# A change to a kernel

A Trainium2 kernel in raw Bass for eight cores. Each change is traced through the code before it is run; then its result is given, and at the end why.

## The inputs

From the reference program:

~~~python
D_MODEL = 2048
BATCH = 1
SEQ = 8192
DEPTH = 1
HEAD_DIM = 128
N_Q_HEADS = 8
N_KV_HEADS = 2
Q_PER_KV = N_Q_HEADS // N_KV_HEADS
Q_BLOCK = 128
GRID_W = 64
ROPE_THETA = 10000.0
ROPE_PAIRS = HEAD_DIM // 4
GMLP_GROUPS = 4
GMLP_GROUP_DIM = 128
GMLP_WIDTH = GMLP_GROUPS * GMLP_GROUP_DIM
CHUNK = 128
MEM_TOKENS = 256
N_MEM_HEADS = 4
MEM_WIDTH = N_MEM_HEADS * HEAD_DIM
N_BRANCHES = 3
D_FF = 4 * D_MODEL
EPS = 1e-6
ATTN_Q_W = N_Q_HEADS * HEAD_DIM
ATTN_KV_W = N_KV_HEADS * HEAD_DIM
SPLITS = [ATTN_Q_W, ATTN_KV_W, ATTN_KV_W, 2 * GMLP_WIDTH, MEM_WIDTH, N_BRANCHES * D_MODEL]
IN_W = sum(SPLITS)
SPLIT_IDX = list(np.cumsum(SPLITS)[:-1].tolist())
kernel_name = "hybrid_gated_attn_gmlp_memxattn_encoder"
def setup_inputs(seed: int = 0) -> dict:
    key = jax.random.key(seed)
    ks = jax.random.split(key, 24)
    f32 = jnp.float32
    def w(k, shape, fan_in, scale=1.0):
        return jax.random.normal(k, shape, f32) * (scale * fan_in ** -0.5)
    def gain(k, shape):
        return 1.0 + 0.02 * jax.random.normal(k, shape, f32)
    L = DEPTH
    return {
        "x": jax.random.normal(ks[0], (BATCH, SEQ, D_MODEL), f32),
        "mem": jax.random.normal(ks[1], (BATCH, MEM_TOKENS, D_MODEL), f32),
        "norm_mix": gain(ks[2], (L, D_MODEL)),
        "w_in": w(ks[3], (L, D_MODEL, IN_W), D_MODEL),
        "q_norm": gain(ks[4], (L, HEAD_DIM)),
        "k_norm": gain(ks[5], (L, HEAD_DIM)),
        "sgu_norm": gain(ks[6], (L, GMLP_WIDTH)),
        "w_spatial": w(ks[7], (L, GMLP_GROUPS, CHUNK, CHUNK), CHUNK),
        "b_spatial": 1.0 + 0.02 * jax.random.normal(ks[8], (L, GMLP_GROUPS, CHUNK), f32),
        "mem_norm": gain(ks[9], (L, D_MODEL)),
        "w_mem_kv": w(ks[10], (L, D_MODEL, 2 * MEM_WIDTH), D_MODEL),
        "mq_norm": gain(ks[11], (L, HEAD_DIM)),
        "mk_norm": gain(ks[12], (L, HEAD_DIM)),
        "w_attn_o": w(ks[13], (L, ATTN_Q_W, D_MODEL), ATTN_Q_W),
        "w_gmlp_o": w(ks[14], (L, GMLP_WIDTH, D_MODEL), GMLP_WIDTH),
        "w_mem_o": w(ks[15], (L, MEM_WIDTH, D_MODEL), MEM_WIDTH),
        "w_out": w(ks[16], (L, D_MODEL, D_MODEL), D_MODEL, 0.5),
        "norm_ffn": gain(ks[17], (L, D_MODEL)),
        "w_ffn_up": w(ks[18], (L, D_MODEL, D_FF), D_MODEL),
        "w_ffn_down": w(ks[19], (L, D_FF, D_MODEL), D_FF, 0.5),
    }
~~~

## The kernel

This version passes the check below. Parts that the changes do not touch are left out, as marked.

~~~python
import contextlib
import math
import numpy as np
import concourse.bass as bass
import concourse.mybir as mybir
from concourse.bass_utils import run_bass_kernel_spmd
F32 = mybir.dt.float32
BF16 = mybir.dt.bfloat16
AF = mybir.ActivationFunctionType
ALU = mybir.AluOpType
AX = mybir.AxisListType
NCORES = 8
S = 8192
D = 2048
# ... lines 15 to 21 stand in the diff
class Gate:
    def __init__(self, engine):
        self.engine = engine
        self.passed = {}
    def wait_ge(self, sem, value):
        if value > self.passed.get(sem.name, 0):
            self.passed[sem.name] = value
            self.engine.wait_ge(sem, value)
class Steps:
# ... lines 31 to 33 left out
    def up(self):
        self.n += 1
        return self.sem
def build():
    nc = bass.Bass("TRN2", target_bir_lowering=False)
    st = contextlib.ExitStack()
# ... lines 40 to 55 left out
    wkv_d = din("wkv", [128, 16, 512])
    wq_d = din("wq", [128, 16, 1024])
    wqm_d = din("wqm", [128, 16, 512])
    wzu_d = din("wzu", [128, 16, 512])
    wzv_d = din("wzv", [128, 16, 512])
    wp5_d = din("wp5", [16, 128, 4, 2048])
    wout_d = din("wout", [4, 128, 4, 2048])
# ... lines 63 to 71 stand in the diff
        assert off % 4 == 0 and off + n * isz <= ARENA_KB * 1024
        a = arena[:, off // 2: off // 2 + n * isz // 2]
        if dt == F32:
            a = a.bitcast(F32)
        if len(shape) == 2:
            a = a.rearrange("p (a b) -> p a b", b=shape[1])
        elif len(shape) == 3:
            a = a.rearrange("p (a b c) -> p a b c", b=shape[1], c=shape[2])
        return a
    def bank(i, n=1):
        return psum[:, 512 * i:512 * (i + n)]
    def bank16(i):
        return psum[:, 512 * i:512 * (i + 1)].bitcast(BF16)
    sems = {}
    def sg(name):
        if name not in sems:
            sems[name] = st.enter_context(nc.semaphore(name))
        return sems[name]
    def bc(ap, shape):
        return ap.broadcast_to(shape)
# ... lines 92 to 99 left out
    kmT = B(8, [4, 256], BF16)
    vm = B(10, [2, 512], BF16)
    eps_col, w32 = small[:, 0:1], small[:, 2:3]
    g_mix = [gvec[:, c:c + 1] for c in range(16)]
    g_mem = [gvec[:, 16 + c:17 + c] for c in range(16)]
    g_ffn = [gvec[:, 32 + c:33 + c] for c in range(16)]
    g_q, g_k, g_mq, g_mk = (grow[:, i] for i in range(4))
# ... lines 107 to 113 stand in the diff
    attnT = QT
    memoT = B(124, [4, 1024], BF16)
    gmT = B(132, [4, 1024], BF16)
    hid = B(108, [16, 1024], BF16)
    ring = [B(140 + 16 * i, [16, 512], BF16) for i in range(3)]
    kvK = [B(12, [4, 256], F32), B(16, [4, 256], F32)]
    k_sq = B(20, [4, 256], F32)
# ... lines 121 to 132 left out
    r_bc = [B(134, [512], F32), B(136, [512], F32)]
# ... lines 134 to 140 left out
    KVB = [2, 3, 6, 7]
    wq_at = [2 + (12 * c) // 16 for c in range(16)]
    QB = [0, 2, 6]
    qsc = [[B(12, [1024], F32), B(20, [1024], F32), B(28, [1024], F32)],
           [B(16, [1024], F32), B(24, [1024], F32), B(32, [1024], F32)]]
    q_ss, q_sd, q_rs = ([B(132 + 0.5 * k, [8], F32), B(132.25 + 0.5 * k, [8], F32)] for k in range(3))
    qrope = [B(40, [1024], BF16), B(42, [1024], BF16)]
    wqm = B(140, [16, 512], BF16)
# ... lines 149 to 165 stand in the diff
    uT = B(92, [4, 1024], F32)
    memn = B(172, [16, 256], BF16)
    msq = B(180, [16, 256], BF16)
    m_sq, m_qn = B(132, [512], F32), B(134, [512], F32)
    m_ss, m_sd, m_rs = B(136, [4], F32), B(136.25, [4], F32), B(136.5, [4], F32)
    qmn = [B(137, [512], BF16), B(138, [512], BF16)]
    gt1 = [B(196, [512], F32), B(200, [512], F32)]
# ... lines 173 to 185 left out
    acc = [B(56 + 2 * i, [512], F32) for i in range(2)]
    tmpm = [B(60 + 2 * i, [512], F32) for i in range(2)]
    ysrc = [(attnT, 8, 48), (gmT, 4, 56), (memoT, 4, 60)]
# ... lines 189 to 200 left out
    def ring_src(n):
        if n < 16:
            return wp5_d[n]
        if n < 19:
            return wout_d[n - 16]
        g8, i = divmod(n - 19, 8)
        return wup_d[g8 * 4 + i] if i < 4 else wdn_d[g8 * 4 + i - 4]
    NRING = 19 + 32
# ... lines 209 to 214 stand in the diff
        return 16 * (H // 4 + (1 if H % 4 >= 2 else 0))
    def tensor_program(pe):
        w = Gate(pe)
        def mm(out, lhsT, rhs, start, stop):
            return pe.matmul(out, lhsT=lhsT, rhs=rhs, start=start, stop=stop)
        def tr(out, in_):
            return pe.transpose(out=out, in_=in_, identity=ident)
        def kv_mm(T, sub):
            H = 2 * T + sub // 2
            o = (sub % 2) * 128
            w.wait_ge(x_sem(H), x_val(H)) if H >= 2 else None
            w.wait_ge(sg("kv_out"), 4 * (T - 1) + sub + 1)
            for c in range(16):
                i = mm(bank(KVB[sub]), xs[H % 4][:, c, o:o + 128], wkv_g[:, c], c == 0, c == 15)
            i.then_inc(sg("kv_mm"), 1)
        def stat_burst(T, j):
# ... lines 231 to 237 left out
            for k in range(8):
                c = 8 * (j % 2) + k
                jj = c % 4
                i = pe.matmul(psum[32 * jj:32 * jj + 32, o:o + 256], lhsT=ones[:, 0:32], rhs=sqs[j % 2][:, k],
                              start=(c < 4), stop=(c >= 12), tile_position=(0, 32 * jj))
            i.then_inc(sg("burst"), 1)
        def stat_end(T):
            w.wait_ge(sg("stat_cp"), T + 1)
            w.wait_ge(sg("rt_sd"), T)
            if T - 1 >= NT - 2:
                w.wait_ge(sg("rbc_sd"), T - 1 - (NT - 2) + 1)
            for sub in range(4):
                i = mm(psum[:, 512 + sub:513 + sub], sd_bc[:, sub * 128:(sub + 1) * 128], w32, True, True)
            i.then_inc(sg("st4"), 1)
            if T >= NT - 2:
                w.wait_ge(sg("epsq"), T - (NT - 2) + 1)
                mm(bank(1), w32m, sd_bc, True, True).then_inc(sg("stbc"), 1)
        def k_tr(T):
# ... lines 256 to 258 left out
            for sub in range(4):
                for h in range(2):
                    j = sub * 2 + h
                    i = tr(bank16(4 + T % 2)[:, j * 128:(j + 1) * 128], krope[T % 2][:, sub, h * 128:(h + 1) * 128])
            i.then_inc(sg("k_tr"), 1)
        w.wait_ge(sg("const"), 4)
        for hh in range(2):
            for c in range(16):
# ... lines 267 to 269 left out
                for sub in (2 * hh, 2 * hh + 1):
                    i = mm(bank(KVB[sub]), xs[hh][:, c, (sub % 2) * 128:(sub % 2) * 128 + 128], wkv_g[:, c], c == 0, c == 15)
# ... lines 272 to 276 left out
        for T in range(NT):
# ... lines 278 to 293 left out
        def q_mm(tt):
# ... lines 295 to 297 left out
            if tt < 3:
                w.wait_ge(sg("kv_out"), 64)
                w.wait_ge(sg("rbc_sd"), 2)
            else:
                w.wait_ge(sg("q_scl"), tt - 2)
            for half in range(2):
                for c in range(16):
                    i = mm(bank(QB[tt % 3] + half), xs[H % 4][:, c, o:o + 128], wq_g[:, c, half * 512:(half + 1) * 512],
                           c == 0, c == 15)
            i.then_inc(sg("q_mm"), 1)
        def q_tr(tt):
            w.wait_ge(sg("q_rope"), tt + 1)
            w.wait_ge(sg("k_cp"), NT)
            w.wait_ge(sg("q_cp"), tt - 1)
            for h in range(8):
                i = tr(bank16(4 + tt % 2)[:, h * 128:(h + 1) * 128], qrope[tt % 2][:, h * 128:(h + 1) * 128])
            i.then_inc(sg("q_tr"), 1)
        q_mm(0)
        q_mm(1)
        k_tr(NT - 1)
        for tt in range(8):
            if tt + 2 < 8:
# ... lines 320 to 374 stand in the diff
            i.then_inc(sg("p3_mm"), 1)
        def p3_tr(tt):
            w.wait_ge(sg("nh_out"), tt + 1)
            w.wait_ge(sg("qm_cp"), tt - 1)
# ... lines 379 to 398 stand in the diff
            w.wait_ge(sg("nh_ps"), 8)
            for c in range(16):
                i = mm(bank((KMB, VMB)[half][mt]), memn[:, c, mt * 128:(mt + 1) * 128],
                       wmkv[:, c, half * 512:(half + 1) * 512], c == 0, c == 15)
            i.then_inc(sg("mem_proj"), 1)
        def k_mem_tr(mt):
            w.wait_ge(sg("nh_out"), 9 + mt)
            w.wait_ge(sg("qm_cp"), 7 + mt)
# ... lines 407 to 421 stand in the diff
        zu(4)
        p3_tr(7)
        zu(5)
        mem_proj(0, 0)
        zu(6)
        mem_proj(1, 0)
        zu(7)
# ... lines 429 to 432 left out
        def m_scores(u):
            h, qt = u % 4, u // 4
            w.wait_ge(sg("km_cp"), 2)
            w.wait_ge(sg("qm_cp"), 4 * (qt + 1))
            if u == 0:
                w.wait_ge(sg("nh_ps"), 9)
            elif u == 1:
# ... lines 440 to 442 left out
            for mt in range(2):
                i = mm(bank(MSB[u % 2] + mt), kmT[:, h, mt * 128:(mt + 1) * 128], qmT[:, h, qt * 512:(qt + 1) * 512], True, True)
            i.then_inc(sg("m_scores"), 1)
        def m_out(tt):
            qt, o = tt // 4, (tt % 4) * 128
            w.wait_ge(sg("m_exp"), 4 * (qt + 1))
# ... lines 449 to 452 left out
            for h in range(4):
                for mt in range(2):
                    mm(psum[:, 2048 + h * 128:2048 + (h + 1) * 128], pm_[qt * 4 + h][:, mt, o:o + 128],
                       vm[:, mt, h * 128:(h + 1) * 128], mt == 0, mt == 1)
                for mt in range(2):
                    i = mm(psum[:, 2816 + h:2817 + h], pm_[qt * 4 + h][:, mt, o:o + 128], ones[:, 0:1], mt == 0, mt == 1)
            i.then_inc(sg("m_out"), 1)
        def m_tr(tt):
            w.wait_ge(sg("m_on"), tt + 1)
            for h in range(4):
                i = tr(bank16(5)[:, h * 128:(h + 1) * 128], on[tt % 2][:, h * 128:(h + 1) * 128])
            i.then_inc(sg("m_tr"), 1)
        def zv_mm(tt):
            w.wait_ge(sg("d_wzv"), 16)
            w.wait_ge(sg("gelu"), 8 + tt - 1)
            for c in range(16):
                i = mm(bank(tt % 2), hT[:, c, tt * 128:(tt + 1) * 128], wzv[:, c], c == 0, c == 15)
            i.then_inc(sg("zv_mm"), 1)
        def zv_mix(tt):
# ... lines 472 to 476 left out
            for g in range(4):
                i = mm(psum[:, o + g * 128:o + (g + 1) * 128], vn[tt % 2][:, g * 128:(g + 1) * 128],
# ... lines 479 to 506 left out
        def gate(it, br):
            c, t = divmod(it, 2)
            n = 3 * it + br
            w.wait_ge(ring_sem(c), ring_val(c))
            w.wait_ge(sg("gelu"), 16)
            w.wait_ge(sg("sig"), n - 1)
            wv = ring_of(c).rearrange("p a (b c) -> p (a b) c", c=128)
            for k in range(16):
                i = mm(bank(n % 2), wv[:, br * 16 + k], hT[:, k, t * 512:(t + 1) * 512], k == 0, k == 15)
            i.then_inc(sg("gate_mm"), 1)
        def branch(it, br):
# ... lines 518 to 523 stand in the diff
                w.wait_ge(sg("mo_cp"), 4 * (t + 1))
            w.wait_ge(sg("gated"), n - 1)
            wv = ring_of(c).rearrange("p a (b c) -> p (a b) c", c=128)
            for k in range(nk):
                i = mm(bank(2 + n % 2), wv[:, base + k], src[:, k, t * 512:(t + 1) * 512], k == 0, k == nk - 1)
            i.then_inc(sg("br_mm"), 1)
# ... lines 530 to 562 left out
        def ssq(u):
            t, c = divmod(u, 16)
            w.wait_ge(sg("sq2"), u + 1)
            mm(bank(6 + t), ones, sq2[u % 4], c == 0, c == 15).then_inc(sg("ssq"), 1)
        w.wait_ge(sg("merged"), 32)
        for u in range(32):
            t, c = divmod(u, 16)
            cg, cc = divmod(c, 4)
# ... lines 571 to 576 left out
            for k in range(16):
                i = mm(bank(u % 6), wo[:, k, cc * 128:(cc + 1) * 128], mergedT[:, k, t * 512:(t + 1) * 512], k == 0, k == 15)
# ... lines 579 to 583 left out
        def up_block(n, a, j, jj, t):
# ... lines 585 to 589 left out
            for k in range(16):
                i = mm(bank(a % 2), wt[:, k, jj * 128:(jj + 1) * 128], h2T[:, k, t * 512:(t + 1) * 512], k == 0, k == 15)
            i.then_inc(sg("up_mm"), 1)
        def down_block(n, b, cc, t):
# ... lines 594 to 597 left out
            for j in range(16):
                if b % 32 < 2:
                    w.wait_ge(sg("hid"), t * 8 + j + 1 if G == 0 and j < 8 else 32 * G + 2 * j + t + 1)
                i = mm(bank(2 + b % 2), wt[:, j, cc * 128:(cc + 1) * 128], hid[:, j, t * 512:(t + 1) * 512], j == 0, j == 15)
# ... lines 602 to 620 left out
    def scalar_program(act):
        w = Gate(act)
        def ev(out, in_, func, **kw):
            return act.activation(out=out, in_=in_, func=func, **kw)
        def squares(T, j):
# ... lines 626 to 632 left out
            ev(sqs[j % 2], xs[H % 4][:, 8 * (j % 2):8 * (j % 2) + 8], AF.Square).then_inc(sg("sq_act"), 1)
        def stat_copy(T):
# ... lines 635 to 638 left out
            ev(sd_bc, bank(0), AF.Copy).then_inc(sg("stat_cp"), 1)
        def stat_root(T):
            w.wait_ge(sg("st4"), T + 1)
            w.wait_ge(sg("const"), 1)
            ev(sdt[T % 2], psum[:, 512:516], AF.Sqrt, scale=1.0 / D, bias=eps_col).then_inc(sg("rt_sd"), 1)
            if T >= NT - 2:
                o = T - (NT - 2)
                ev(epsq[o], psum[:, 512:516], AF.Copy, scale=EPS / D, bias=EPS * EPS).then_inc(sg("epsq"), 1)
                w.wait_ge(sg("stbc"), o + 1)
                ev(r_bc[o], bank(1), AF.Sqrt, scale=1.0 / D, bias=eps_col).then_inc(sg("rbc_sd"), 1)
        def kv_evac(T, sub):
            r = rtok[T % 2][:, sub:sub + 1]
# ... lines 651 to 657 stand in the diff
            w.wait_ge(sg("k_ss"), 2 * (T - 1) + i + 1)
            ev(k_sq[:, hs], kvK[T % 2][:, hs], AF.Square).then_inc(sg("k_sq"), 1)
        def k_sqrt(T):
            w.wait_ge(sg("k_ss"), 2 * T + 2)
            ev(k_sd, k_ss, AF.Sqrt, scale=1.0 / 128.0, bias=eps_col).then_inc(sg("k_sd"), 1)
        squares(0, 0)
# ... lines 664 to 667 left out
        for T in range(NT):
# ... lines 669 to 687 left out
            if T == 14:
                w.wait_ge(sg("d_grow"), 16)
                for blk, of in ((0, 1), (1, 0), (2, 3), (3, 2)):
                    i = ev(gsw[:, blk * 32:(blk + 1) * 32], g_q[:, of * 32:(of + 1) * 32], AF.Copy)
# ... lines 692 to 695 left out
        def q_sq(tt):
            b = tt % 2
            w.wait_ge(sg("q_mm"), tt + 1)
            w.wait_ge(sg("q_ss"), tt)
            ev(qsc[b][0], bank(QB[tt % 3], 2), AF.Square).then_inc(sg("q_sq"), 1)
        def q_root(tt):
# ... lines 702 to 704 left out
            ev(q_sd[b], q_ss[b], AF.Sqrt, scale=1.0 / 128.0,
               bias=epsq[tt // 4][:, tt % 4:tt % 4 + 1]).then_inc(sg("q_sd"), 1)
        def q_scale(tt):
# ... lines 708 to 710 left out
            for h in range(8):
                o = 512 * QB[tt % 3] + h * 128
                i = ev(qsc[b][1][:, h * 128:(h + 1) * 128], psum[:, o:o + 128], AF.Copy, scale=q_rs[b][:, h:h + 1])
            i.then_inc(sg("q_scl"), 1)
        q_sq(0)
        q_root(0)
        w.wait_ge(sg("krope"), NT)
        q_scale(0)
        for tt in range(7):
            q_sq(tt + 1)
            q_root(tt + 1)
# ... lines 722 to 732 stand in the diff
            else:
                w.wait_ge(sg("mem_proj"), n - 7)
            w.wait_ge(sg("nh_ss"), n)
            ev(m_sq, bank(b), AF.Square).then_inc(sg("nh_sq"), 1)
        def nh_root(n):
            w.wait_ge(sg("nh_ss"), n + 1)
            ev(m_sd, m_ss, AF.Sqrt, scale=1.0 / 128.0, bias=eps_col).then_inc(sg("nh_sd"), 1)
        def gelu_in(gi):
            if gi < 8:
# ... lines 742 to 748 stand in the diff
            w.wait_ge(sg("gelu_in"), gi + 1)
# ... lines 750 to 761 stand in the diff
            for tt in (2 * i, 2 * i + 1):
                nh_sq(tt, 6 + tt % 2)
# ... lines 764 to 772 stand in the diff
        gelu_in(4)
        gelu_sig(4)
        gelu_in(5)
        gelu_sig(5)
        nh_sq(8, KMB[0])
        nh_root(8)
        gelu_in(6)
        gelu_sig(6)
        nh_sq(9, KMB[1])
        nh_root(9)
        gelu_in(7)
        gelu_sig(7)
        for mt in range(2):
            w.wait_ge(sg("mem_proj"), 3 + mt)
            ev(vm[:, mt], bank(VMB[mt]), AF.Copy).then_inc(sg("vm_cp"), 1)
        def m_exp(u):
            w.wait_ge(sg("m_scores"), u + 1)
            ev(pm_[u], bank(MSB[u % 2], 2).rearrange("p (a b) -> p a b", b=512), AF.Exp, scale=SCALE).then_inc(sg("m_exp"), 1)
        def zv_sq(tt):
            w.wait_ge(sg("gelu"), 8 + tt + 1)
            w.wait_ge(sg("v_ss"), tt)
            ev(vsq, vg[tt], AF.Square).then_inc(sg("v_sq"), 1)
        def zv_root(lo, hi):
            w.wait_ge(sg("v_ss"), hi)
            ev(vsd[:, lo:hi], vss[:, lo:hi], AF.Sqrt, scale=1.0 / 512.0, bias=eps_col).then_inc(sg("v_sd"), 1)
        def zv_gelu(tt):
            gelu_in(8 + tt)
            gelu_sig(8 + tt)
# ... lines 801 to 822 left out
        def sigmoid(it, br):
            n = 3 * it + br
            w.wait_ge(sg("gate_mm"), n + 1)
            w.wait_ge(sg("gated"), n - 5)
            ev(gs[it % 2][br], bank(n % 2), AF.Sigmoid).then_inc(sg("sig"), 1)
# ... lines 828 to 832 left out
        for it in range(32):
            for br in range(3):
                if (it, br) != (0, 0):
                    sigmoid(it, br)
        for u in range(32):
# ... lines 838 to 840 left out
            ev(sq2[u % 4], xres[:, c, t * 512:(t + 1) * 512], AF.Square).then_inc(sg("sq2"), 1)
            if u == 18:
                w.wait_ge(sg("ssq"), 16)
                ev(r2a[0], bank(6), AF.Sqrt, scale=1.0 / D, bias=eps_col).then_inc(sg("r2a"), 1)
        w.wait_ge(sg("ssq"), 32)
        ev(r2a[1], bank(7), AF.Sqrt, scale=1.0 / D, bias=eps_col).then_inc(sg("r2a"), 1)
        for a in range(128):
            w.wait_ge(sg("up_mm"), a + 1)
            w.wait_ge(sg("hid"), a - 1)
            ev(rsq[a % 2], bank(a % 2), AF.Relu).then_inc(sg("relu"), 1)
    def vector_program(dve):
        w = Gate(dve)
        step = Steps(sg("dve_step"))
        def tt_(out, in0, in1, op):
            return dve.tensor_tensor(out=out, in0=in0, in1=in1, op=op)
        def own():
            w.wait_ge(step.sem, step.n)
        dve.memset(eps_col, EPS).then_inc(sg("const"), 1)
# ... lines 859 to 864 stand in the diff
            for c in range(4 * q, 4 * q + 4):
                dve.tensor_scalar(out=wkv_g[:, c], in0=wkv_f[q][:, c % 4], scalar1=g_mix[c], scalar2=None,
                                  op0=ALU.mult).then_inc(sg("wkv_g"), 1)
        def square2(T):
            H = 2 * T + 1
            if H < 2:
# ... lines 871 to 876 left out
            tt_(sqs[0], src, src, ALU.mult).then_inc(sg("sq_dve"), 1)
        def stat_recip(T):
            w.wait_ge(sg("rt_sd"), T + 1)
            dve.reciprocal(out=rtok[T % 2], in_=sdt[T % 2]).then_inc(sg("rtok"), 1)
# ... lines 881 to 886 left out
        def k_tab(T, which, f, lo, n):
            if f == 0:
                return bc(trow[T % 2][:, which, :, lo:lo + n].unsqueeze(2), [128, 4, 2, n])
            return bc(tcol[:, which, lo:lo + n].unsqueeze(1).unsqueeze(1), [128, 4, 2, n])
        def k_rope_a(T):
            src = kvK[T % 2]
            w.wait_ge(sg("k_sd"), T + 1)
            dve.reciprocal(out=k_rs, in_=k_sd).then_inc(step.up(), 1)
            own()
            for i in range(2):
                tt_(gh(k_qn[:, 2 * i:2 * i + 2]), gh(src[:, 2 * i:2 * i + 2]),
                    bc(k_rs[:, 4 * i:4 * i + 4].unsqueeze(2), [128, 4, 128]), ALU.mult).then_inc(step.up(), 1)
            own()
            w.wait_ge(sg("d_grow"), 16)
            for i in range(2):
                qn = gh(k_qn[:, 2 * i:2 * i + 2])
                tt_(qn, qn, bc(g_k.unsqueeze(1), [128, 4, 128]), ALU.mult).then_inc(step.up(), 1)
# ... lines 904 to 906 left out
            for r in range(2):
                for f in range(2):
                    lo, of = 64 * f + 32 * r, 64 * f + 32 * (1 - r)
                    tt_(g4(k_b)[:, :, :, lo:lo + 32], g4(k_qn)[:, :, :, of:of + 32], k_tab(T, 1, f, 32 * r, 32),
                        ALU.mult).then_inc(step.up(), 1)
        def k_rope_b(T):
            own()
            for f in range(2):
                q = g4(k_qn)[:, :, :, 64 * f:64 * f + 64]
                tt_(q, q, k_tab(T, 0, f, 0, 64), ALU.mult).then_inc(step.up(), 1)
            own()
            w.wait_ge(sg("k_tr"), T - 1)
            for i in range(2):
                hs = slice(2 * i, 2 * i + 2)
                o = tt_(krope[T % 2][:, hs], k_qn[:, hs], k_b[:, hs], ALU.add)
            o.then_inc(sg("krope"), 1)
        def k_copy(T):
            w.wait_ge(sg("k_tr"), T + 1)
            dve.tensor_copy(out=KT[:, :, T * 512:(T + 1) * 512].rearrange("p h (s j) -> p h s j", j=128),
                            in_=bank16(4 + T % 2).rearrange("p (s h j) -> p h s j", h=2, j=128)).then_inc(sg("k_cp"), 1)
        square2(0)
        stat_recip(0)
        for T in range(NT):
# ... lines 930 to 938 left out
            for c in range(16):
                if wq_at[c] == T:
                    w.wait_ge(sg(f"d_wqf{c % 2}"), 16 * (c // 2 + 1))
                    dve.tensor_scalar(out=wq_g[:, c], in0=wq_f[c % 2][:, 0], scalar1=g_mix[c], scalar2=None,
                                      op0=ALU.mult).then_inc(sg("wq_g"), 1)
            if T > 0:
                k_copy(T - 1)
            if T == 15:
# ... lines 947 to 949 left out
                tt_(tq[0], tq[0], bc(g_q.unsqueeze(1), [128, 8, 128]), ALU.mult).then_inc(step.up(), 1)
                tt_(tq[1], tq[1], bc(gsw.unsqueeze(1), [128, 8, 128]), ALU.mult).then_inc(step.up(), 1)
# ... lines 952 to 954 left out
        def q_sum(tt):
# ... lines 956 to 962 left out
            dve.reciprocal(out=q_rs[b], in_=q_sd[b]).then_inc(sg("q_rs"), 1)
        r5 = lambda ap: ap.rearrange("p (h f r i) -> p h f r i", f=2, r=2, i=32)
        def q_rope(tt):
            b = tt % 2
            qn, b_ = qsc[b][1], qsc[b][2]
            w.wait_ge(sg("q_scl"), tt + 1)
            own()
            for r in range(2):
                tab = bc(tq[1][:, tt].rearrange("p (f r i) -> p f r i", f=2, r=2, i=32)[:, :, r, :].unsqueeze(1), [128, 8, 2, 32])
                tt_(r5(b_)[:, :, :, r, :], r5(qn)[:, :, :, 1 - r, :], tab, ALU.mult).then_inc(step.up(), 1)
            own()
            tt_(heads(qn), heads(qn), bc(tq[0][:, tt].unsqueeze(1), [128, 8, 128]), ALU.mult).then_inc(step.up(), 1)
            own()
            w.wait_ge(sg("q_tr"), tt - 1)
            if tt < 2:
                w.wait_ge(sg("k_tr"), NT - 1 + tt)
            tt_(qrope[b], qn, b_, ALU.add).then_inc(sg("q_rope"), 1)
        def q_copy(tt):
            w.wait_ge(sg("q_tr"), tt + 1)
            dve.tensor_copy(out=QT[:, :, tt * 128:(tt + 1) * 128],
                            in_=bank16(4 + tt % 2).rearrange("p (h j) -> p h j", j=128)).then_inc(sg("q_cp"), 1)
        q_sum(0)
        k_copy(NT - 1)
        for tt in range(8):
            if tt + 1 < 8:
                q_sum(tt + 1)
# ... lines 989 to 997 stand in the diff
            w.wait_ge(sg(f"d_xo{n % 2}"), 16 * (n // 2 + 1))
# ... lines 999 to 1047 stand in the diff
        def nh_apply(n, b, gain, out):
            w.wait_ge(sg("nh_sd"), n + 1)
            dve.reciprocal(out=m_rs, in_=m_sd).then_inc(step.up(), 1)
            own()
            for i in range(2):
                k = tt_(heads(m_qn)[:, 2 * i:2 * i + 2], heads(bank(b))[:, 2 * i:2 * i + 2],
                        bc(m_rs[:, 2 * i:2 * i + 2].unsqueeze(2), [128, 2, 128]), ALU.mult)
# ... lines 1055 to 1059 left out
            for i in range(2):
                k = tt_(heads(out)[:, 2 * i:2 * i + 2], heads(m_qn)[:, 2 * i:2 * i + 2],
                        bc(gain.unsqueeze(1), [128, 2, 128]), ALU.mult)
# ... lines 1063 to 1066 left out
        def p3_copy(tt):
            w.wait_ge(sg("p3_tr"), tt + 1)
            dve.tensor_copy(out=qmT[:, :, tt * 128:(tt + 1) * 128],
                            in_=bank16(3 + tt % 2)[:, 0:512].rearrange("p (h j) -> p h j", j=128)).then_inc(sg("qm_cp"), 1)
        def gelu(gi, out):
            w.wait_ge(sg("gelu_sq"), gi + 1)
            t1 = gt1[gi % 2]
            dve.scalar_tensor_tensor(out=t1, in0=t1, scalar=1.0, in1=bank(gi % 2), op0=ALU.add,
                                     op1=ALU.mult).then_inc(sg("gelu_in"), 1)
            w.wait_ge(sg("gelu_sig"), gi + 1)
            tt_(out, gt2[gi % 2], bank(gi % 2), ALU.mult).then_inc(sg("gelu"), 1)
        def zu_out(i):
            j, t = i // 2, i % 2
            gelu(i, uT[:, j, t * 512:(t + 1) * 512])
        def mem_norm(lo, hi):
            for c in range(lo, hi):
                dve.scalar_tensor_tensor(out=memn[:, c], in0=memT[:, c], scalar=g_mem[c], in1=mrs2, op0=ALU.mult,
                                         op1=ALU.mult).then_inc(sg("memn"), 1)
        def k_mem_copy(mt):
# ... lines 1086 to 1099 stand in the diff
        dve.reciprocal(out=mrs2, in_=mrs).then_inc(step.up(), 1)
        zu_out(4)
        own()
        mem_norm(0, 8)
        p3_copy(7)
        zu_out(5)
        mem_norm(8, 16)
        nh_sum(8)
        nh_apply(8, KMB[0], g_mk, qmn[0])
        zu_out(6)
        nh_sum(9)
        nh_apply(9, KMB[1], g_mk, qmn[1])
        zu_out(7)
        k_mem_copy(0)
        k_mem_copy(1)
        def m_out(tt):
            w.wait_ge(sg("m_out"), tt + 1)
            r = lr[tt % 2]
            dve.reciprocal(out=r, in_=psum[:, 2816:2820]).then_inc(step.up(), 1)
            own()
            w.wait_ge(sg("m_tr"), tt - 1)
            tt_(heads(on[tt % 2]), heads(bank(4)), bc(r.unsqueeze(2), [128, 4, 128]), ALU.mult).then_inc(sg("m_on"), 1)
        def m_copy(tt):
            w.wait_ge(sg("m_tr"), tt + 1)
            dve.tensor_copy(out=memoT[:, :, tt * 128:(tt + 1) * 128],
                            in_=bank16(5)[:, 0:512].rearrange("p (h j) -> p h j", j=128)).then_inc(sg("mo_cp"), 1)
# ... lines 1126 to 1130 left out
        def zv_recip(n, lo, hi):
            w.wait_ge(sg("v_sd"), n)
            dve.reciprocal(out=vrs[:, lo:hi], in_=vsd[:, lo:hi]).then_inc(step.up(), 1)
            own()
        def zv_norm(tt):
            w.wait_ge(sg("mix"), tt - 1)
            w.wait_ge(sg("d_sgu"), 16)
            dve.scalar_tensor_tensor(out=vn[tt % 2], in0=vg[tt], scalar=vrs[:, tt:tt + 1], in1=sgu, op0=ALU.mult,
                                     op1=ALU.mult).then_inc(sg("vn"), 1)
        def zv_mix(tt):
# ... lines 1141 to 1143 left out
            tt_(gtmp, bank(6 + tt % 2), bsp, ALU.add).then_inc(sg("mix_ps"), 1)
            w.wait_ge(sg("mix_ps"), tt + 1)
            tt_(gmT[:, :, tt * 128:(tt + 1) * 128], gtmp.rearrange("p (g i) -> p g i", i=128),
                uT[:, :, tt * 128:(tt + 1) * 128], ALU.mult).then_inc(sg("gm"), 1)
# ... lines 1148 to 1175 left out
        def gated(it, br):
            i2 = it % 2
            n = 3 * it + br
            c, t = divmod(it, 2)
            a, x = acc[i2], tmpm[i2]
# ... lines 1181 to 1184 left out
            if br == 0:
                tt_(a, gs[i2][0], y, ALU.mult).then_inc(sg("gated"), 1)
            else:
                tt_(x, gs[i2][br], y, ALU.mult).then_inc(sg("gated"), 1)
                w.wait_ge(sg("gated"), n + 1)
                if br == 1:
                    tt_(a, a, x, ALU.add).then_inc(step.up(), 1)
                else:
                    tt_(mergedT[:, c, t * 512:(t + 1) * 512], a, x, ALU.add).then_inc(sg("merged"), 1)
# ... lines 1194 to 1226 left out
        def h2_norm(t, c):
            tsl = slice(t * 512, (t + 1) * 512)
            dve.scalar_tensor_tensor(out=h2T[:, c, tsl], in0=xres[:, c, tsl], scalar=g_ffn[c], in1=r2b[t], op0=ALU.mult,
                                     op1=ALU.mult).then_inc(sg("h2"), 1)
        def h2_recip(t):
            w.wait_ge(sg("r2a"), t + 1)
            dve.reciprocal(out=r2b[t], in_=r2a[t]).then_inc(step.up(), 1)
            own()
        for u in range(32):
            t, c = divmod(u, 16)
            tsl = slice(t * 512, (t + 1) * 512)
            w.wait_ge(sg(f"d_xres{c // 4}{t}"), 16)
            w.wait_ge(sg("out_mm"), u + 1)
            tt_(xres[:, c, tsl], xres[:, c, tsl], bank(u % 6), ALU.add).then_inc(sg("xadd"), 1)
# ... lines 1241 to 1249 left out
        def relu_sq(a, j, t):
            w.wait_ge(sg("relu"), a + 1)
            tt_(hid[:, j, t * 512:(t + 1) * 512], rsq[a % 2], rsq[a % 2], ALU.mult).then_inc(sg("hid"), 1)
        def x_down(b, c, t):
            tsl = slice(t * 512, (t + 1) * 512)
            w.wait_ge(sg("down_mm"), b + 1)
            w.wait_ge(sg("xdown"), b - 31)
            tt_(xres[:, c, tsl], xres[:, c, tsl], bank(2 + b % 2), ALU.add).then_inc(sg("xdown"), 1)
# ... lines 1258 to 1273 left out
    def gpsimd_program(pool):
# ... lines 1275 to 1277 left out
        def x_load(H):
            if H >= 4:
                T, half = divmod(H - 4, 2)
# ... lines 1281 to 1285 left out
        def ring_load(n):
# ... lines 1287 to 1289 left out
            elif n == 1:
                w.wait_ge(sg("zv_mm"), 8)
            elif n == 2:
                w.wait_ge(sg("m_out"), 8)
            elif m < OUT0:
# ... lines 1295 to 1299 left out
            elif m < FFN0:
                w.wait_ge(sg("out_mm"), 16 + 4 * (m - OUT0 + 1))
            else:
                G, i = divmod(m - FFN0, 8)
                if i >= 4:
                    w.wait_ge(sg("down_mm"), 32 * G + 8 * (i - 3))
                elif G == 0 and i < 2:
# ... lines 1307 to 1313 left out
        x_load(2)
        x_load(3)
        load(ident, ident_d, sg("d_ident"))
        for H in range(4, 2 * NT):
            x_load(H)
        w.wait_ge(sg("q_mm"), 8)
        load(wqm, wqm_d, sg("d_wqm"))
# ... lines 1321 to 1327 stand in the diff
        w.wait_ge(sg("p3_mm"), 8)
        load(wzv, wzv_d, sg("d_wzv"))
        for n in range(GATE0, OUT0):
            ring_load(n)
        for n in range(OUT0, FFN0):
            ring_load(n)
        w.wait_ge(sg("br_mm"), 96)
# ... lines 1335 to 1353 left out
        for T in range(NT):
# ... lines 1355 to 1385 left out
    block = st.enter_context(nc.Block())
# ... lines 1387 to 1401 left out
    st.close()
# ... lines 1403 to 1420 left out
def _prep_inputs(inputs):
# ... lines 1422 to 1440 left out
    for c in range(16):
        cs = slice(c * 128, (c + 1) * 128)
        for br in range(3):
            wp5[c, :, br * 16:(br + 1) * 16, :] = _chunked(w_in[:, 3072 + br * 2048 + c * 128: 3072 + br * 2048 + (c + 1) * 128], 128)
# ... lines 1445 to 1495 left out
~~~

## The check

Each version is built for the chip and then run in the instruction-level simulator with its race detector on. The run must end, and the outputs must be finite and agree with the reference within bounds. A version can fail by a data race, a semaphore race, a deadlock, NaN or inf, wrong values, a read of memory that it has not written, or a refusal by the build. The simulator fills memory that was never written with NaN and refuses most reads of bytes that still belong to an earlier tile.

## Change 1, to the kernel above

~~~diff
--- before.py
+++ after.py
@@ -15,7 +15,7 @@
 TOK = S // NCORES
 EPS = 1e-6
 SCALE = 128.0 ** -0.5
-ARENA_KB = 206
+ARENA_KB = 206.5
 NT = 16
 C1 = 0.044715
 C2 = 2.0 * math.sqrt(2.0 / math.pi)
@@ -63,9 +63,11 @@
     wup_d = din("wup", [16, 128, 4, 2048])
     wdn_d = din("wdn", [16, 128, 4, 2048])
     outT = nc.dram_tensor("outT", [128, 16, TOK], F32, kind="ExternalOutput").ap()
-    arena = st.enter_context(nc.sbuf_tensor("arena", [128, ARENA_KB * 512], BF16))
+    arena = st.enter_context(nc.sbuf_tensor("arena", [128, int(ARENA_KB * 512)], BF16))
     psum = st.enter_context(nc.psum_tensor("psum", [128, 4096], F32))
     def B(off_kb, shape, dt):
+        if off_kb >= 108:
+            off_kb += 0.5
         isz = 4 if dt == F32 else 2
         n = int(np.prod(shape))
         off = int(off_kb * 1024)
@@ -107,7 +109,7 @@
     hT = B(12, [16, 1024], BF16)
     xres = B(12, [16, 1024], F32)
     KT = B(44, [2, 8192], BF16)
-    V = B(76, [64, 256], BF16)
+    V = B(76, [64, 258], BF16)
     mergedT = B(76, [16, 1024], BF16)
     h2T = B(76, [16, 1024], BF16)
     QT = B(108, [8, 1024], BF16)
@@ -149,17 +151,16 @@
     wzu = B(156, [16, 512], BF16)
     wzv = B(140, [16, 512], BF16)
     xo = [B(124, [2, 512], F32), B(128, [2, 512], F32)]
-    pp = [B(172 + 2 * i, [2, 512], BF16) for i in range(8)]
-    accw = [B(188 + 2 * i, [512], F32) for i in range(2)]
-    lsum = B(196, [512], F32)
-    rl2 = B(198, [512], F32)
-    ones_f = B(200, [128], F32)
-    w32b = B(200.5, [32], BF16)
-    SB2 = [0, 2]
+    GS, NB = 3, 2
+    pp = [B(188 + GS * i, [GS, 512], BF16) for i in range(4)]
+    o_tok = B(172, [64, 128], BF16)
+    o_raw = [B(200 + 2.25 * i, [4, 129], F32) for i in range(2)]
+    o_rec = [B(204.5 + 0.25 * i, [4], F32) for i in range(2)]
     units = [(h, qt) for qt in range(2) for h in range(8)]
     NU = len(units)
-    NP = 32
-    NG = NP * NU
+    NS = 64 * NU
+    NG = -(-NS // GS)
+    OTB = (2, 5)
     qmT = B(188, [4, 1024], BF16)
     wmkv = B(44, [16, 1024], BF16)
     memT = B(76, [16, 256], F32)
@@ -209,6 +210,10 @@
     GATE0, OUT0, FFN0 = 0, 16, 19
     def heads(ap):
         return ap.rearrange("p (h d) -> p h d", d=128)
+    def group(g):
+        return range(GS * g, min(GS * (g + 1), NS))
+    def out_at(j):
+        return 512 * 6 + 129 * j if j < 3 else 512 * 7
     def x_sem(H):
         return sg(f"d_xs{H % 4}")
     def x_val(H):
@@ -320,55 +325,54 @@
                 q_mm(tt + 2)
             if tt >= 1:
                 q_tr(tt - 1)
+        LATE_Q = next(g for g in range(6, 12) if g % NB == NB - 1)
         def scores(g):
-            h, qt = units[g // NP]
-            w.wait_ge(sg("q_cp"), 4 * (qt + 1))
+            if g < NB:
+                w.wait_ge(sg("q_scl"), 8)
+                w.wait_ge(sg("q_cp"), 7)
+            else:
+                w.wait_ge(sg("exp"), g - NB + 1)
+            if g == LATE_Q:
+                q_tr(7)
+                w.wait_ge(sg("q_cp"), 8)
             w.wait_ge(sg("k_cp"), NT)
-            if g < 2:
-                w.wait_ge(sg("q_scl"), 8)
-            else:
-                w.wait_ge(sg("exp"), g - 1)
-            for i in range(2):
-                kt = (g % NP) * 2 + i
-                m = mm(bank(SB2[g % 2] + i), KT[:, h // 4, kt * 128:(kt + 1) * 128], QT[:, h, qt * 512:(qt + 1) * 512], True, True)
+            for i, n in enumerate(group(g)):
+                (h, qt), kt = units[n // 64], n % 64
+                m = mm(bank(GS * (g % NB) + i), KT[:, h // 4, kt * 128:(kt + 1) * 128], QT[:, h, qt * 512:(qt + 1) * 512], True, True)
             m.then_inc(sg("scores"), 1)
-        def part_sum(ui):
-            w.wait_ge(sg("lsum"), ui + 1)
-            mm(bank(6 + ui % 2), ones_f, lsum, True, True).then_inc(sg("part_sum"), 1)
-        for g in range(2):
+        def values(g, u):
+            hk = units[u][0] // 4
+            mine = [(i, n % 64) for i, n in enumerate(group(g)) if n // 64 == u]
+            for j in (3, 0, 1, 2):
+                if mine[0][1] == 0:
+                    w.wait_ge(sg("o_raw"), 2 * (u - 1) + (1 if j == 3 else 2))
+                for i, kt in mine:
+                    m = pe.matmul(psum[:, out_at(j):out_at(j) + 129], lhsT=pp[g % 4][:, i, j * 128:(j + 1) * 128],
+                                  rhs=V[:, kt, 128 * hk:128 * hk + 129], start=(kt == 0 and j in (3, 0)), stop=kt == 63,
+                                  skip_group_check=True)
+                if mine[-1][1] == 63 and j in (3, 2):
+                    m.then_inc(sg("av"), 1)
+            return m
+        for g in range(NB):
             scores(g)
+        w.wait_ge(sg("const"), 5)
+        ahead = NB
         for g in range(NG):
-            ui, gp = divmod(g, NP)
-            h, qt = units[ui]
-            ob, lb = 4 + ui % 2, 6 + ui % 2
-            if g + 2 < NG:
-                scores(g + 2)
+            if ahead <= g + NB and ahead < NG:
+                scores(ahead)
+                ahead += 1
             w.wait_ge(sg("exp"), g + 1)
-            if gp == 0:
-                w.wait_ge(sg("attn_out"), ui - 1)
-                w.wait_ge(sg("q_cp"), 7 + min(ui, 1))
-            for i in range(2):
-                kt = gp * 2 + i
-                m = mm(bank(ob), V[:, kt, (h // 4) * 128:(h // 4 + 1) * 128], pp[g % 8][:, i], kt == 0, kt == 63)
-            if gp == NP - 1:
-                m.then_inc(sg("attn_av"), 1)
-            elif ui == NU - 1 and gp == 15:
+            for k, u in enumerate(sorted({n // 64 for n in group(g)})):
+                if k == 1 and ahead < NG:
+                    scores(ahead)
+                    ahead += 1
+                m = values(g, u)
+            if g == (NS - 33) // GS:
                 m.then_inc(sg("v_half"), 1)
-            if gp % 4 == 3:
-                w.wait_ge(sg("const"), 6)
-                for j in range(4):
-                    m = pe.matmul(psum[32 * j:32 * j + 32, 512 * lb:512 * lb + 512], lhsT=w32b, rhs=pp[(g - 3 + j) % 8][:, 1],
-                                  start=gp == 3, stop=gp == NP - 1, tile_position=(0, 32 * j))
-                m.then_inc(sg("quad"), 1)
-            if g == 3:
-                q_tr(7)
-            if ui > 0 and gp == 6:
-                part_sum(ui - 1)
         def p3_mm(tt):
             w.wait_ge(sg("d_wqm"), 16)
             w.wait_ge(sg("h"), 32)
-            if tt == 1:
-                w.wait_ge(sg("attn_out"), NU)
+            w.wait_ge(sg("o_raw"), 2 * NU)
             w.wait_ge(sg("nh_ps"), tt - 1)
             for c in range(16):
                 i = mm(bank(6 + tt % 2), hT[:, c, tt * 128:(tt + 1) * 128], wqm[:, c], c == 0, c == 15)
@@ -379,20 +383,31 @@
             for h in range(4):
                 i = tr(bank16(3 + tt % 2)[:, h * 128:(h + 1) * 128], qmn[tt % 2][:, h * 128:(h + 1) * 128])
             i.then_inc(sg("p3_tr"), 1)
+        def o_tr(tt):
+            w.wait_ge(sg("o_done"), 8 if tt < 4 else NU)
+            w.wait_ge(sg("exp"), NG)
+            w.wait_ge(sg("at_cp"), tt - 1)
+            for h in range(8):
+                i = tr(bank16(OTB[tt % 2])[:, h * 128:(h + 1) * 128], o_tok[:, 8 * tt + h])
+            i.then_inc(sg("o_tr"), 1)
         def zu(i):
             j, t = i // 2, i % 2
             w.wait_ge(sg("d_wzu"), 16)
+            w.wait_ge(sg("h"), 32)
+            w.wait_ge(sg("exp"), NG)
             w.wait_ge(sg("gelu"), i - 1)
             for c in range(16):
                 m = mm(bank(i % 2), wzu[:, c, j * 128:(j + 1) * 128], hT[:, c, t * 512:(t + 1) * 512], c == 0, c == 15)
             m.then_inc(sg("zu_mm"), 1)
         def mem_stat():
             w.wait_ge(sg("msq"), 4)
+            w.wait_ge(sg("at_cp"), 8)
             for c in range(16):
                 i = mm(psum[:, 512 * 5:512 * 5 + 256], ones, msq[:, c], c == 0, c == 15)
             i.then_inc(sg("mem_stat"), 1)
         def mem_proj(mt, half):
             w.wait_ge(sg("memn"), 16)
+            w.wait_ge(sg("at_cp"), 8)
             w.wait_ge(sg("d_wmkv0"), 16)
             w.wait_ge(sg("d_wmkv1"), 16)
             w.wait_ge(sg("mem_sd"), 1)
@@ -407,15 +422,24 @@
             for h in range(4):
                 i = tr(bank16(3 + mt)[:, h * 128:(h + 1) * 128], qmn[mt][:, h * 128:(h + 1) * 128])
             i.then_inc(sg("km_tr"), 1)
+        zu(0)
         p3_mm(0)
-        part_sum(NU - 1)
-        zu(0)
+        o_tr(0)
+        o_tr(1)
         p3_mm(1)
+        o_tr(2)
+        o_tr(3)
         for i in range(1, 4):
             p3_mm(2 * i)
             p3_tr(2 * i - 2)
+            if i == 1:
+                o_tr(4)
+                o_tr(5)
             p3_mm(2 * i + 1)
             p3_tr(2 * i - 1)
+            if i == 1:
+                o_tr(6)
+                o_tr(7)
             zu(i)
         p3_tr(6)
         mem_stat()
@@ -518,6 +542,8 @@
             c, t = divmod(it, 2)
             n = 3 * it + br
             src, nk, base = ysrc[br]
+            if br == 0:
+                w.wait_ge(sg("at_cp"), 4 * (t + 1))
             if br == 1:
                 w.wait_ge(sg("gm"), 4 * (t + 1))
             if br == 2:
@@ -651,7 +677,9 @@
             w.wait_ge(sg("rtok"), T + 1)
             w.wait_ge(sg("kv_mm"), 4 * T + sub + 1)
             ev(kvK[T % 2][:, sub], psum[:, 512 * KVB[sub]:512 * KVB[sub] + 256], AF.Copy, scale=r)
-            ev(V[:, T * 4 + sub], psum[:, 512 * KVB[sub] + 256:512 * KVB[sub] + 512], AF.Copy, scale=r).then_inc(sg("kv_out"), 1)
+            ev(V[:, T * 4 + sub].rearrange("p (a b) -> p a b", b=129)[:, :, 0:128],
+               psum[:, 512 * KVB[sub] + 256:512 * KVB[sub] + 512].rearrange("p (a b) -> p a b", b=128), AF.Copy,
+               scale=r).then_inc(sg("kv_out"), 1)
         def k_sq_half(T, i):
             hs = slice(2 * i, 2 * i + 2)
             w.wait_ge(sg("kv_out"), 4 * T + 2 * i + 2)
@@ -722,11 +750,9 @@
             q_scale(tt + 1)
         w.wait_ge(sg("q_mm"), 8)
         for g in range(NG):
+            n = len(group(g))
             w.wait_ge(sg("scores"), g + 1)
-            if g >= 8:
-                w.wait_ge(sg("quad"), (g - 8) // 4 + 1)
-                w.wait_ge(sg("acc"), g - 7)
-            ev(pp[g % 8], bank(SB2[g % 2], 2).rearrange("p (a b) -> p a b", b=512), AF.Exp, scale=SCALE).then_inc(sg("exp"), 1)
+            ev(pp[g % 4][:, 0:n], bank(GS * (g % NB), n).rearrange("p (a b) -> p a b", b=512), AF.Exp, scale=SCALE).then_inc(sg("exp"), 1)
         def nh_sq(n, b):
             if n < 8:
                 w.wait_ge(sg("p3_mm"), n + 1)
@@ -742,7 +768,6 @@
                 w.wait_ge(sg("zu_mm"), gi + 1)
             else:
                 w.wait_ge(sg("zv_mm"), gi - 7)
-            w.wait_ge(sg("attn_out"), NU)
             w.wait_ge(sg("gelu"), gi - 1)
             ev(gt1[gi % 2], bank(gi % 2), AF.Square, scale=math.sqrt(C1)).then_inc(sg("gelu_sq"), 1)
         def gelu_sig(gi):
@@ -750,12 +775,13 @@
             ev(gt2[gi % 2], gt1[gi % 2], AF.Sigmoid, scale=C2).then_inc(sg("gelu_sig"), 1)
         def mem_sq(lo, hi):
             w.wait_ge(sg("d_mem"), 16)
+            w.wait_ge(sg("o_tr"), 8)
             for c4 in range(lo, hi):
                 ev(msq[:, 4 * c4:4 * c4 + 4], memT[:, 4 * c4:4 * c4 + 4], AF.Square).then_inc(sg("msq"), 1)
+        gelu_in(0)
+        gelu_sig(0)
         nh_sq(0, 6)
         nh_root(0)
-        gelu_in(0)
-        gelu_sig(0)
         nh_sq(1, 7)
         nh_root(1)
         for i in range(1, 4):
@@ -764,9 +790,9 @@
                 nh_root(tt)
             gelu_in(i)
             gelu_sig(i)
-            if i == 1:
+            if i == 2:
                 mem_sq(0, 2)
-            elif i == 2:
+            elif i == 3:
                 mem_sq(2, 4)
         w.wait_ge(sg("mem_stat"), 1)
         ev(mrs, psum[:, 512 * 5:512 * 5 + 256], AF.Sqrt, scale=1.0 / D, bias=eps_col).then_inc(sg("mem_sd"), 1)
@@ -859,6 +885,7 @@
         dve.memset(w32, 1.0 / 32.0).then_inc(sg("const"), 1)
         dve.memset(ones, 1.0).then_inc(sg("const"), 1)
         dve.memset(w32m, 1.0 / 32.0).then_inc(sg("const"), 1)
+        dve.memset(V[:, :, 128:129], 1.0).then_inc(sg("const"), 1)
         w.wait_ge(sg("d_gvec"), 16)
         for q in range(4):
             w.wait_ge(sg(f"d_wkv{q}"), 16)
@@ -989,9 +1016,6 @@
             q_rope(tt)
             if tt >= 1:
                 q_copy(tt - 1)
-        dve.memset(ones_f, 1.0).then_inc(sg("const"), 1)
-        w.wait_ge(sg("q_mm"), 8)
-        dve.memset(w32b, 1.0 / 32.0).then_inc(sg("const"), 1)
         def h_step(i):
             t, q, c = i // 16, (i // 2) % 8, i % 2
             n = i // 2
@@ -999,49 +1023,32 @@
             own()
             dve.scalar_tensor_tensor(out=hT[:, 2 * q + c, t * 512:(t + 1) * 512], in0=xo[q % 2][:, c], scalar=g_mix[2 * q + c],
                                      in1=r_bc[t], op0=ALU.mult, op1=ALU.mult).then_inc(sg("h"), 1)
-        def recip_part(ui, pc):
-            csl = slice(pc * 128, (pc + 1) * 128)
-            if pc == 0:
-                w.wait_ge(sg("part_sum"), ui + 1)
-                w.wait_ge(sg("attn_out"), ui)
-            dve.reciprocal(out=rl2[:, csl], in_=bank(6 + ui % 2)[:, csl]).then_inc(step.up(), 1)
-        def attn_norm(ui):
-            h, qt = units[ui]
+        def out_copy(u, k):
+            w.wait_ge(sg("av"), 2 * u + k + 1)
+            if k == 0:
+                dve.tensor_copy(out=o_raw[u % 2][:, 3], in_=psum[:, 512 * 7:512 * 7 + 129]).then_inc(sg("o_raw"), 1)
+            else:
+                dve.tensor_copy(out=o_raw[u % 2][:, 0:3].rearrange("p a b -> p (a b)"),
+                                in_=psum[:, 512 * 6:512 * 6 + 387]).then_inc(sg("o_raw"), 1)
+        def out_norm(u):
+            h, qt = units[u]
+            lo, den = (0, 128) if h < 4 else (1, 0)
+            w.wait_ge(sg("o_raw"), 2 * u + 2)
+            dve.reciprocal(out=o_rec[u % 2], in_=o_raw[u % 2][:, :, den]).then_inc(step.up(), 1)
             own()
-            w.wait_ge(sg("attn_av"), ui + 1)
-            tt_(attnT[:, h, qt * 512:(qt + 1) * 512], bank(4 + ui % 2), rl2, ALU.mult).then_inc(sg("attn_out"), 1)
-        hn = 0
-        for g in range(NG):
-            ui, gp = divmod(g, NP)
-            a = accw[ui % 2]
-            w.wait_ge(sg("exp"), g + 1)
-            w.wait_ge(sg("acc"), g)
-            if gp == 0:
-                dve.tensor_copy(out=a, in_=pp[g % 8][:, 0]).then_inc(sg("acc"), 1)
-            else:
-                tt_(a, a, pp[g % 8][:, 0], ALU.add).then_inc(sg("acc"), 1)
-            if g == 3:
-                q_copy(7)
-            if g in (8, 12):
-                o = (g - 8) // 4
-                w.wait_ge(sg("rbc_sd"), 2)
-                dve.reciprocal(out=r_bc[o], in_=r_bc[o]).then_inc(step.up(), 1)
-            if ui > 0:
-                if gp in (9, 11, 13, 15):
-                    recip_part(ui - 1, (gp - 9) // 2)
-                if gp == 18:
-                    attn_norm(ui - 1)
-                if gp in (19, 23, 27) and hn < 32:
-                    h_step(hn)
-                    hn += 1
-            if gp == NP - 1:
-                w.wait_ge(sg("quad"), 8 * (ui + 1))
-                w.wait_ge(sg("acc"), g + 1)
-                w.wait_ge(sg("part_sum"), ui)
-                tt_(lsum, a, bank(6 + ui % 2), ALU.add).then_inc(sg("lsum"), 1)
-        for pc in range(4):
-            recip_part(NU - 1, pc)
-        attn_norm(NU - 1)
+            tt_(o_tok.rearrange("p (t h) d -> p t h d", h=8)[:, 4 * qt:4 * qt + 4, h], o_raw[u % 2][:, :, lo:lo + 128],
+                bc(o_rec[u % 2].unsqueeze(2), [128, 4, 128]), ALU.mult).then_inc(sg("o_done"), 1)
+        q_copy(7)
+        w.wait_ge(sg("rbc_sd"), 2)
+        for o in range(2):
+            dve.reciprocal(out=r_bc[o], in_=r_bc[o]).then_inc(step.up(), 1)
+        w.wait_ge(sg("exp"), 1)
+        for u in range(NU):
+            for i in range(3 * u, min(3 * u + 3, 32)):
+                h_step(i)
+            out_copy(u, 0)
+            out_copy(u, 1)
+            out_norm(u)
         def nh_sum(n):
             w.wait_ge(sg("nh_sq"), n + 1)
             dve.reduce_sum(out=m_ss, in_=heads(m_sq), axis=AX.X).then_inc(sg("nh_ss"), 1)
@@ -1086,14 +1093,28 @@
             w.wait_ge(sg("km_tr"), mt + 1)
             dve.tensor_copy(out=kmT[:, :, mt * 128:(mt + 1) * 128],
                             in_=bank16(3 + mt)[:, 0:512].rearrange("p (h m) -> p h m", m=128)).then_inc(sg("km_cp"), 1)
+        def o_copy(tt):
+            w.wait_ge(sg("o_tr"), tt + 1)
+            dve.tensor_copy(out=attnT[:, :, tt * 128:(tt + 1) * 128],
+                            in_=bank16(OTB[tt % 2]).rearrange("p (h j) -> p h j", j=128)).then_inc(sg("at_cp"), 1)
+        zu_out(0)
         p3_post(0)
-        zu_out(0)
+        o_copy(0)
+        o_copy(1)
         p3_post(1)
+        o_copy(2)
+        o_copy(3)
         for i in range(1, 4):
             p3_copy(2 * i - 2)
             p3_post(2 * i)
+            if i == 1:
+                o_copy(4)
+                o_copy(5)
             p3_copy(2 * i - 1)
             p3_post(2 * i + 1)
+            if i == 1:
+                o_copy(6)
+                o_copy(7)
             zu_out(i)
         p3_copy(6)
         w.wait_ge(sg("mem_sd"), 1)
@@ -1321,7 +1342,7 @@
         load(wzu, wzu_d, sg("d_wzu"))
         w.wait_ge(sg("q_rope"), 8)
         load(wsT, wsT_d, sg("d_wsT"))
-        w.wait_ge(sg("scores"), 12 * NP)
+        w.wait_ge(sg("scores"), (12 * 64 - 1) // GS + 1)
         load(wmkv[:, 0:8], wmkv_d[:, 0:8, :], sg("d_wmkv0"))
         w.wait_ge(sg("scores"), NG)
         load(wmkv[:, 8:16], wmkv_d[:, 8:16, :], sg("d_wmkv1"))
~~~

### Trace

1. The hunks in order.
- `ARENA_KB` goes from 206 to 206.5, `int()` is added, and `B` moves every offset of 108 or more up by 0.5.
- `V` becomes `[64, 258]`.
- `pp` becomes four slots of `[3, 512]`. `o_tok`, `o_raw` and `o_rec` are new. `accw`, `lsum`, `rl2`, `ones_f` and `w32b` go.
- `group` and `out_at` are new.
- `scores` uses banks 0-5. `values` accumulates in banks 6-7. `q_tr(7)` moves to `LATE_Q`. Semaphores `av`, `o_raw` and `o_done` are new.
- `p3_mm`, `zu`, `mem_stat` and `mem_proj` get new waits. `o_tr` (banks 2, 5) is new, and the order is rearranged.
- `branch` waits on `at_cp`.
- `kv_evac` writes V in a 129 stride.
- The ACT exp loop loses its `quad` and `acc` waits. `gelu_in` loses `attn_out`. `mem_sq` waits on `o_tr` and runs one trip later.
- DVE gains the V memset and loses the `ones_f` and `w32b` memsets. Its attention loop is replaced, and `o_copy` is added.
- The `wmkv` load threshold is changed.

2. Space. The arena is 206.5·1024 = 211456 bytes. The Trainium skill (SBUF) gives about 208 KiB usable, so the arena alone leaves about 1,400. Other SBUF tensors, if any, are in left-out lines. V is 64·258·2 = 33024 bytes, 76 to 108.25 KB, and its tail lies in the gap opened below QT at 108.5. Offsets of 108 and up keep their mutual distances. `uT` ends at 108.

3. New places, before the shift: `o_tok` 172-188, `pp` 188-200, `o_raw` 200-202.016 and 202.25-204.266, `o_rec` at 204.5 and 204.75. With 0.5 added the last ends near 205.27, inside the arena. These are mutually disjoint and clear of wqm (140-156) and wzu (156-172). A left-out buffer in 204-206 cannot be judged.

4. V contents. `kv_evac` views 258 as (2,129) and writes columns 0-127 and 129-256. The memset writes column 128. For hk=0 the rhs is columns 0-128, value columns then the one. For hk=1 it is 128-256, the one then values. Column 257 is never read. `out_norm` uses (lo, den) = (0,128) or (1,0), which matches. The ones are the fifth `const` increment, and PE waits `const` 5 before the first `values`. The early PE wait for 4 still covers the first four memsets.
Could the early memset hit load staging in V's range? Places of `wkv_f`, `wq_f` and the first x loads are left out, so this stays unjudged.

5. PSUM accumulation. For kt=0 the order is j=3 (start, bank 7), j=0 (start, bank 6), then j=1 and j=2 without start, at columns 129 and 258 of bank 6. Per the Trainium skill's PSUM page, the start clears bits over the whole bank on the written quadrants, and a matmul without it overwrites where the bit is clear. So j=1 and j=2 overwrite at kt=0 and add afterwards. Could a start wipe an open group? The only start in bank 6 is j=0 at kt=0, before j=1 and j=2 of that unit. It does not. Columns reach 387 of 512.

6. Unit change at g=21: n = 63, 64, 65. `values(21,0)` ends unit 0 and raises `av` at j=3, then j=2. `scores(24)` is issued, then `values(21,1)` begins with kt=0. Its j=3 waits `o_raw` 1 and j=0 waits 2, the two copies of unit 0. DVE's `out_copy(0,0)` waits `av` 1 and reads bank 7, while PE is in bank 6. No bank is shared.

7. `pp` reuse without `quad`. Normally `scores(g)` is issued in trip g-2, so `values(g-4)` precedes it. At the split `scores(24)` stands in trip 21, still after `values(20)`, and slot 24%4 = 0 is the one `values(20)` read. Matmuls complete in program order (TensorE page), so the `scores` count proves the read is finished. In trip 22 ahead is 25, not ≤ 24, so the lead does not grow. Bank reuse: `scores(g)` waits `exp` g-1, which covers group g-2. Last: NG = 342 and group 341 holds n=1023 only; ACT reads one bank.

8. Start of attention. Banks 4 and 5 held `q_tr(6)` and `q_tr(5)`; `q_cp` 7 and `k_cp` NT free them. `q_scl` 8 frees 0-3, 6 and 7. LATE_Q is 7: `scores(7)` waits `exp` 6, so group 5 in banks 3-5 has been read. `q_tr(7)` uses bank 5, `q_cp` 8 is awaited, then the scores write. DVE's `q_copy(7)` comes before any wait on attention, so no cycle forms. The qt=1 queries are first used at n=512.

9. DVE loop. `h_step` takes 3u to 3u+2, all 32 by u=10. It overwrites `qrope` only after `q_copy(7)` saw `q_tr` 8. The xo reload waits are left out. `out_norm` waits `o_raw` 2u+2, and `own()` orders the reciprocal before its use. The output slice `[4qt:4qt+4, h]` has shape [128,4,128], equal to the inputs; `o_tr` reads 8·tt+h, the same numbering.

10. `v_half` at g=(1024-33)//3 = 330, n 990-992: n=991 is kt 31 of unit 15. memT's 16384 bytes touch V rows 0-31 (31·516 = 15996), all read by then. The `wmkv` threshold is 767//3+1 = 256 groups, n to 767, the end of unit 11 and of kv head 0.

11. After attention, run as queues. PE: zu(0), p3_mm(0), o_tr 0-1, p3_mm(1), o_tr 2-3. DVE: zu_out(0), p3_post(0), o_copy 0-1, p3_post(1), o_copy 2-3. ACT: gelu 0, nh 0, nh 1. `o_tr(2)` needs `at_cp` 1, after p3_post(0), which needs only p3_mm(0). p3_post(1) needs p3_mm(1), issued before `o_tr(2)`.
At i=1, p3_mm(2) needs `nh_ps` 1, `o_tr(4)` `at_cp` 3 and `o_tr(6)` `at_cp` 5; DVE reaches each without needing a later PE item. `mem_sq` wants `o_tr` 8, reached before zu(1). Nothing loops.

12. Overlays after attention. Does `gt1[1]` (200-202) hit `o_raw[0]` while DVE reads it? ACT writes it after `zu_mm` 2, and zu(1) follows `o_tr(4)`, which waits `o_done` 16. `gt1[0]` and `qmT` lie over `pp`; both are written after PE work that follows all `values`. msq lies over `o_tok`, held by `o_tr` 8, and memn follows `mem_sd`. attnT is QT: `o_copy` follows `o_tr`, after `exp` NG. Banks 2 and 5 wait `at_cp` tt-1, and `mem_stat` waits `at_cp` 8. `p3_mm` into 6 and 7 waits `o_raw` 32.

13. Removed semaphores `attn_out`, `acc`, `quad`, `lsum`, `part_sum` and `attn_av` have no printed wait remaining. `branch` br=0 now waits `at_cp` 4(t+1), which covers its half.

14. Weighing. No printed line gives a fault. The riskiest new access is the exp write to a four-slot `pp`, closed by `w.wait_ge(sg("scores"), g + 1)` with PE order. What remains is hidden, among it staging under the V memset, buffers near 204-206 and the xo reload waits. The forecast is that the version passes.

Verdict before the run: it passes the check (chance of passing: 72 in 100).

### Result

The version passed the check. It also gave the right result on a Trainium2 chip.

## Why change 1 passed

A near version failed with a data race:

~~~text
PsumBankConflict: PSUM bank conflict (core 0): DVE READ(psum) and the earlier PE WRITE(psum) both use PSUM bank 6, partitions 0-31, and nothing orders them: the earlier instruction is PE instruction #2377 and engine DVE is only synchronized with PE instructions through #2375.
Prior Instruction I-2714 :  PE Matmult out=[dt.float32@psum_set+3330:[[4096, 128], [1, 129]]] in=[dt.bfloat16@arena_set+55166:[[105728, 128], [1, 129]], dt.bfloat16@arena_set+98304:[[105728, 128], [1, 128]]] start_tensor_calc=False stop_tensor_calc=True tile_size=(128, 128) tile_position=(0, 0)  update:S[av]++1
[cut]
~~~

From that version to this one (the hunks that bear on the fault; 4 others are left out):

~~~diff
--- before.py
+++ after.py
@@ -212,6 +213,6 @@
     def group(g):
         return range(GS * g, min(GS * (g + 1), NS))
-    def out_at(n):
-        return 512 * (6 + (n % 6) // 3) + 129 * (n % 3)
+    def out_at(j):
+        return 512 * 6 + 129 * j if j < 3 else 512 * 7
     def x_sem(H):
         return sg(f"d_xs{H % 4}")
@@ -343,13 +344,12 @@
             hk = units[u][0] // 4
             mine = [(i, n % 64) for i, n in enumerate(group(g)) if n // 64 == u]
-            for j in range(4):
-                n = 4 * u + j
-                fresh = j == 0 or (n % 6) // 3 != ((n - 1) % 6) // 3
+            for j in (3, 0, 1, 2):
                 if mine[0][1] == 0:
-                    w.wait_ge(sg("o_done"), n - 5)
+                    w.wait_ge(sg("o_raw"), 2 * (u - 1) + (1 if j == 3 else 2))
                 for i, kt in mine:
-                    m = pe.matmul(psum[:, out_at(n):out_at(n) + 129], lhsT=pp[g % 4][:, i, j * 128:(j + 1) * 128],
-                                  rhs=V[:, kt, 128 * hk:128 * hk + 129], start=(kt == 0 and fresh), stop=kt == 63, skip_group_check=True)
-                if mine[-1][1] == 63:
+                    m = pe.matmul(psum[:, out_at(j):out_at(j) + 129], lhsT=pp[g % 4][:, i, j * 128:(j + 1) * 128],
+                                  rhs=V[:, kt, 128 * hk:128 * hk + 129], start=(kt == 0 and j in (3, 0)), stop=kt == 63,
+                                  skip_group_check=True)
+                if mine[-1][1] == 63 and j in (3, 2):
                     m.then_inc(sg("av"), 1)
             return m
@@ -1019,15 +1024,19 @@
             dve.scalar_tensor_tensor(out=hT[:, 2 * q + c, t * 512:(t + 1) * 512], in0=xo[q % 2][:, c], scalar=g_mix[2 * q + c],
                                      in1=r_bc[t], op0=ALU.mult, op1=ALU.mult).then_inc(sg("h"), 1)
-        def out_chunk(u, j):
+        def out_copy(u, k):
+            w.wait_ge(sg("av"), 2 * u + k + 1)
+            if k == 0:
+                dve.tensor_copy(out=o_raw[u % 2][:, 3], in_=psum[:, 512 * 7:512 * 7 + 129]).then_inc(sg("o_raw"), 1)
+            else:
+                dve.tensor_copy(out=o_raw[u % 2][:, 0:3].rearrange("p a b -> p (a b)"),
+                                in_=psum[:, 512 * 6:512 * 6 + 387]).then_inc(sg("o_raw"), 1)
+        def out_norm(u):
             h, qt = units[u]
-            n = 4 * u + j
-            at = out_at(n)
-            lo, den = (at, at + 128) if h < 4 else (at + 1, at)
-            r = o_r[n % 4]
-            w.wait_ge(sg("av"), n + 1)
-            dve.reciprocal(out=r, in_=psum[:, den:den + 1]).then_inc(step.up(), 1)
+            lo, den = (0, 128) if h < 4 else (1, 0)
+            w.wait_ge(sg("o_raw"), 2 * u + 2)
+            dve.reciprocal(out=o_rec[u % 2], in_=o_raw[u % 2][:, :, den]).then_inc(step.up(), 1)
             own()
-            dve.tensor_scalar(out=o_tok[:, 8 * (4 * qt + j) + h], in0=psum[:, lo:lo + 128], scalar1=r, scalar2=None,
-                              op0=ALU.mult).then_inc(sg("o_done"), 1)
+            tt_(o_tok.rearrange("p (t h) d -> p t h d", h=8)[:, 4 * qt:4 * qt + 4, h], o_raw[u % 2][:, :, lo:lo + 128],
+                bc(o_rec[u % 2].unsqueeze(2), [128, 4, 128]), ALU.mult).then_inc(sg("o_done"), 1)
         q_copy(7)
         w.wait_ge(sg("rbc_sd"), 2)
@@ -1038,6 +1047,7 @@
             for i in range(3 * u, min(3 * u + 3, 32)):
                 h_step(i)
-            for j in range(4):
-                out_chunk(u, j)
+            out_copy(u, 0)
+            out_copy(u, 1)
+            out_norm(u)
         def nh_sum(n):
             w.wait_ge(sg("nh_sq"), n + 1)
~~~

The place most likely to break was DVE reading a finished accumulator while PE still writes its bank. The near version packed three 129-column chunks per bank with `512 * (6 + (n % 6) // 3) + 129 * (n % 3)` and raised `av` after each chunk, so `out_chunk` could read one chunk of bank 6 while PE wrote a later one.

The message fits. Output 3330 is 3072 + 258, the third place of bank 6. Its operands are V row 63 for kv head 0 and `pp` slot 1, item 0, j=2: the last matmul of chunk j=2, in unit 0 or a later unit with the same slot. Item 0 is the unit's only item in that group, so each chunk ends there in one matmul with no wait between. #2377 is then chunk j=2 and #2375, the last one DVE was ordered after, is chunk j=0. The reader is the `out_chunk` of j=0, whose `av` count came two chunks earlier. Different columns do not help: the Trainium skill's PSUM page says a different address in the same bank and quadrant still collides.

This version raises `av` only where `mine[-1][1] == 63 and j in (3, 2)`, with `for j in (3, 0, 1, 2)`. Bank 7 holds j=3 alone; bank 6 is announced after j=2, its last writer. Going back, `w.wait_ge(sg("o_raw"), 2 * (u - 1) + (1 if j == 3 else 2))` keeps PE out until each bank is copied.

The trace in hindsight. The forecast was right. Step 6 decided it: `av` comes at j=3 and then j=2, and the next unit waits `o_raw` 1 for bank 7 and 2 for bank 6, so no bank has two users. The last step ranks the `pp` slots as the riskiest access, while the near version's run points to accumulator bank 6, which steps 5 and 6 had closed. Steps 3, 4 and 9 left doubts on unprinted lines: buffers near 204-206, staging under the V memset, the xo reload waits. The pass shows no fault there. The message's row length of 105728 elements confirms step 2's 211456 bytes.

To carry over. When several accumulators share a PSUM bank, check that the semaphore releasing a reader is raised after the last write to that bank, not after the chunk being read, and that the next write to the bank waits for the read.
